# Start-up reordering around the parameter transpose, a finer first weight split, and a new division of the output scaling between engines

A Trainium2 kernel in raw Bass, reviewed for correctness before it was run.

## The reference

~~~python
import math
import jax, jax.numpy as jnp
from jax import lax
import numpy as np
D_MODEL = 2048
BATCH = 1
SEQ = 256
DEPTH = 2
N_A_LAYERS = DEPTH // 2
N_B_LAYERS = DEPTH - N_A_LAYERS
CONV_WIDTH = 31
CONV_DIM = D_MODEL
HEAD_DIM = 128
N_HEADS = D_MODEL // HEAD_DIM
ATTN_DIM = N_HEADS * HEAD_DIM
DILATED_GROUPS = ((128, 1), (512, 4), (2048, 16))
N_GROUPS = len(DILATED_GROUPS)
BLOCK = 128
N_BUCKETS = 32
MAX_EXACT = N_BUCKETS // 2
MAX_DISTANCE = 2048
EPS = 1e-6
kernel_name = "yoco_conformer_dilated_hybrid"
def rmsnorm(x, g):
    xf = x.astype(jnp.float32)
    y = xf * lax.rsqrt(jnp.mean(xf * xf, axis=-1, keepdims=True) + EPS)
    return (y * g.astype(jnp.float32)).astype(x.dtype)
def t5_bucket(dist):
    large = MAX_EXACT + (jnp.log(jnp.maximum(dist, 1).astype(jnp.float32) / MAX_EXACT)
                         / math.log(MAX_DISTANCE / MAX_EXACT)
                         * (N_BUCKETS - MAX_EXACT)).astype(jnp.int32)
    large = jnp.minimum(large, N_BUCKETS - 1)
    return jnp.where(dist < MAX_EXACT, dist, large)
def conformer_mixer(h, w_in, conv_w, conv_b, ln_g, ln_b, w_out):
    proj = jnp.einsum('bsd,de->bse', h, w_in)
    a, b, z = jnp.split(proj, 3, axis=-1)
    u = a * jax.nn.sigmoid(b)
    c = lax.conv_general_dilated(u, conv_w[:, None, :].astype(u.dtype), (1,),
                                 [(CONV_WIDTH - 1, 0)],
                                 dimension_numbers=('NWC', 'WIO', 'NWC'),
                                 feature_group_count=CONV_DIM) + conv_b
    cf = c.astype(jnp.float32)
    mu = jnp.mean(cf, axis=-1, keepdims=True)
    var = jnp.mean(jnp.square(cf - mu), axis=-1, keepdims=True)
    cn = (cf - mu) * lax.rsqrt(var + EPS) * ln_g.astype(jnp.float32) + ln_b.astype(jnp.float32)
    y = jax.nn.silu(cn).astype(h.dtype) * jax.nn.silu(z)
    return jnp.einsum('bse,ed->bsd', y, w_out)
def dilated_branch(q, k, v, window, dil, rel_bias):
    B, S, H, Dh = q.shape
    L = S // dil
    w_sub = window // dil
    nb = -(-L // BLOCK)
    Lp = nb * BLOCK
    N = B * dil
    def to_blocks(t):
        t = t.reshape(B, L, dil, H, Dh).transpose(0, 2, 1, 3, 4).reshape(N, L, H, Dh)
        t = jnp.pad(t, ((0, 0), (0, Lp - L), (0, 0), (0, 0)))
        return t.reshape(N, nb, BLOCK, H, Dh)
    def with_prev(t):
        prev = jnp.pad(t[:, :-1], ((0, 0), (1, 0), (0, 0), (0, 0), (0, 0)))
        return jnp.concatenate([prev, t], axis=2)
    qb = to_blocks(q).astype(jnp.float32)
    kk = with_prev(to_blocks(k)).astype(jnp.float32)
    vv = with_prev(to_blocks(v)).astype(jnp.float32)
    delta = (jnp.arange(BLOCK)[:, None] + BLOCK) - jnp.arange(2 * BLOCK)[None, :]
    local = (delta >= 0) & (delta <= w_sub)
    key_pos = jnp.arange(nb)[:, None] * BLOCK - BLOCK + jnp.arange(2 * BLOCK)[None, :]
    mask = local[None] & (key_pos >= 0)[:, None, :]
    bias = rel_bias[t5_bucket(jnp.clip(delta, 0) * dil)]
    bias = bias.astype(jnp.float32).transpose(2, 0, 1)
    s = jnp.einsum('nbqhd,nbkhd->nbhqk', qb, kk) * (HEAD_DIM ** -0.5) + bias
    s = jnp.where(mask[None, :, None], s, -jnp.inf)
    m = jnp.max(s, axis=-1, keepdims=True)
    p = jnp.exp(s - m)
    den = jnp.sum(p, axis=-1, keepdims=True)
    o = jnp.einsum('nbhqk,nbkhd->nbqhd', p, vv) / den.transpose(0, 1, 3, 2, 4)
    lse = (m + jnp.log(den))[..., 0].transpose(0, 1, 3, 2)
    def from_blocks(t):
        rest = t.shape[3:]
        t = t.reshape(N, Lp, *rest)[:, :L].reshape(B, dil, L, *rest)
        return jnp.swapaxes(t, 1, 2).reshape(B, S, *rest)
    return from_blocks(o), from_blocks(lse)
def shared_kv(x, kv_norm, w_kv):
    B, S, _ = x.shape
    kv = jnp.einsum('bsd,de->bse', rmsnorm(x, kv_norm), w_kv)
    parts = jnp.split(kv, 2 * N_GROUPS, axis=-1)
    return [(parts[2 * g].reshape(B, S, N_HEADS, HEAD_DIM),
             parts[2 * g + 1].reshape(B, S, N_HEADS, HEAD_DIM)) for g in range(N_GROUPS)]
def dilated_mixer(h, w_in, w_out, kv, rel_bias):
    B, S, _ = h.shape
    parts = jnp.split(jnp.einsum('bsd,de->bse', h, w_in), N_GROUPS + 1, axis=-1)
    outs, lses = [], []
    for g, (window, dil) in enumerate(DILATED_GROUPS):
        q = parts[g].reshape(B, S, N_HEADS, HEAD_DIM)
        o, lse = dilated_branch(q, kv[g][0], kv[g][1], window, dil, rel_bias)
        outs.append(o)
        lses.append(lse)
    alpha = jax.nn.softmax(jnp.stack(lses), axis=0)
    o = jnp.sum(alpha[..., None] * jnp.stack(outs), axis=0).reshape(B, S, ATTN_DIM)
    y = o.astype(h.dtype) * jax.nn.silu(parts[-1])
    return jnp.einsum('bse,ed->bsd', y, w_out)
def setup_inputs(seed: int = 0) -> dict:
    key = jax.random.key(seed)
    ks = jax.random.split(key, 16)
    f32 = jnp.float32
    D, E = D_MODEL, CONV_DIM
    nrm = lambda k, shape, scale: jax.random.normal(k, shape, f32) * scale
    return {
        "x": nrm(ks[0], (BATCH, SEQ, D), 1.0),
        "a_norm": 1.0 + nrm(ks[1], (N_A_LAYERS, D), 0.02),
        "a_w_in": nrm(ks[2], (N_A_LAYERS, D, 3 * E), D ** -0.5),
        "a_conv_w": nrm(ks[3], (N_A_LAYERS, CONV_WIDTH, E), CONV_WIDTH ** -0.5),
        "a_conv_b": nrm(ks[4], (N_A_LAYERS, E), 0.02),
        "a_ln_g": 1.0 + nrm(ks[5], (N_A_LAYERS, E), 0.02),
        "a_ln_b": nrm(ks[6], (N_A_LAYERS, E), 0.02),
        "a_w_out": nrm(ks[7], (N_A_LAYERS, E, D), E ** -0.5),
        "kv_norm": 1.0 + nrm(ks[8], (D,), 0.02),
        "w_kv": nrm(ks[9], (D, 2 * N_GROUPS * ATTN_DIM), D ** -0.5),
        "b_norm": 1.0 + nrm(ks[10], (N_B_LAYERS, D), 0.02),
        "b_w_in": nrm(ks[11], (N_B_LAYERS, D, (N_GROUPS + 1) * ATTN_DIM), D ** -0.5),
        "b_w_out": nrm(ks[12], (N_B_LAYERS, ATTN_DIM, D), ATTN_DIM ** -0.5),
        "rel_bias": nrm(ks[13], (N_BUCKETS, N_HEADS), 0.2),
        "final_norm": 1.0 + nrm(ks[14], (D,), 0.02),
    }
def reference(x, a_norm, a_w_in, a_conv_w, a_conv_b, a_ln_g, a_ln_b, a_w_out,
              kv_norm, w_kv, b_norm, b_w_in, b_w_out, rel_bias, final_norm):
    kv = None
    for layer in range(DEPTH):
        if layer < N_A_LAYERS:
            i = layer
            x = x + conformer_mixer(rmsnorm(x, a_norm[i]), a_w_in[i], a_conv_w[i], a_conv_b[i],
                                    a_ln_g[i], a_ln_b[i], a_w_out[i])
        else:
            if kv is None:
                kv = shared_kv(x, kv_norm, w_kv)
            j = layer - N_A_LAYERS
            x = x + dilated_mixer(rmsnorm(x, b_norm[j]), b_w_in[j], b_w_out[j], kv, rel_bias)
    return rmsnorm(x, final_norm)
_drawn_inputs = setup_inputs
def setup_inputs(seed=0):
    import zlib
    import numpy as np
    out = dict(_drawn_inputs(seed))
    spreads = {}
    factors = {'a_norm': 5.271,
     'a_conv_b': 3.67,
     'a_ln_g': 6.616,
     'a_ln_b': 7.917,
     'kv_norm': 8.0,
     'b_norm': 8.0,
     'rel_bias': 3.376,
     'final_norm': 2.785}
    for name, (base, spread) in spreads.items():
        noise = np.random.default_rng([zlib.crc32(name.encode()), seed]).standard_normal(out[name].shape)
        drawn = base * np.exp(spread * noise) if base else spread * noise
        out[name] = __import__('jax').numpy.asarray(drawn.astype(out[name].dtype))
    for name, factor in factors.items():
        out[name] = (out[name] * factor).astype(out[name].dtype)
    return out
~~~

## The kernel before

This version passed the check below.

Parts that the change does not touch are left out, as marked.

~~~python
import math
from contextlib import ExitStack
import concourse.bass as bass
from concourse import mybir
import numpy as np
F32 = mybir.dt.float32
F32R = mybir.dt.float32r
ALU = mybir.AluOpType
ACT = mybir.ActivationFunctionType
AX = mybir.AxisListType
P = 128
S = 256
D = 2048
KT = D // P
TT = S // P
HEADS = D // P
GROUPS = ((128, 1), (512, 4), (2048, 16))
NG = len(GROUPS)
TAPS = 31
BUCKETS = 32
MAX_DISTANCE = 2048
EPS = 1e-6
MASKED = -1e30
SCALE = float(P) ** -0.5
SLAB = 2048
HALF = SLAB // 2
CHUNK = 512
CHUNKS = D // CHUNK
RKT = 4
BIAS_W = 2 * S
A_NORM, KV_NORM, B_NORM, CONV_B, LN_G, LN_B = range(6)
VECTORS = 6
TAP_BLOCKS, TAP_REST = divmod(TAPS * KT, P)
class Stream:
    def __init__(self, base, count, per_turn, ring, half_ring, lo_base):
        self.base, self.count, self.per_turn = base, count, per_turn
        self.ring, self.half_ring, self.lo_base = ring, half_ring, lo_base
    def slot(self, j):
        return RAW_SLOTS - self.ring + j % self.ring
    def half_slot(self, half):
        return HALF_SLOTS - self.half_ring + half % self.half_ring
    def slabs_before(self, turn):
        return self.base + turn * self.per_turn
    def mm_halves(self, turn, half):
        return 2 * self.base + turn * (2 * self.per_turn) + (half + 1)
    def lo_halves(self, turn, half):
        return self.lo_base + turn * (2 * self.per_turn) + (half + 1)
RAW_SLOTS, HALF_SLOTS = 5, 6
U_RING = 4
PAIR_TAPS = 28
SEEDED_FROM = 2
ACC_BANKS = (4, 5, 7)
MEAN_SLAB, SQUARE_SLOT, VAR_SLAB, STD_SLOT = 7, 10, 10, 12
SPREAD = 8
TILE = 2 * (S + SPREAD)
Y_LOOP_SLABS = (4, 11, 14)
PART = KT * S
AB = Stream(0, 2 * KT, 4, 4, 4, 0)
ZS = Stream(AB.base + AB.count, KT, 4, 4, 4, AB.lo_base + 2 * AB.count)
A_OUT = Stream(ZS.base + ZS.count, CHUNKS * KT // RKT, KT // RKT, 4, 4, ZS.lo_base + 2 * ZS.count)
QKV = Stream(A_OUT.base + A_OUT.count, HEADS * (3 * NG + 1), 3 * NG + 1, 5, 5, 0)
B_OUT = Stream(QKV.base + QKV.count, A_OUT.count, A_OUT.per_turn, 4, 4, A_OUT.lo_base + 2 * A_OUT.count)
def fills(stream, slot):
    n = 0
    for s in (AB, ZS, A_OUT, QKV, B_OUT):
        if s is stream:
            return n
# ... lines 68 to 72 left out
def build(nc, x, a_norm, a_w_in, a_conv_w, a_conv_b, a_ln_g, a_ln_b, a_w_out, kv_norm, w_kv, b_norm,
          b_w_in, b_w_out, rel_bias, final_norm, bucket_rows, out):
    ctx = ExitStack()
    with ctx:
        def sb(name, shape, dt=F32):
            return ctx.enter_context(nc.sbuf_tensor(name, shape, dt))
        def shared(*tensors):
            with ExitStack() as early:
                return [early.enter_context(nc.sbuf_tensor(n, s, d)) for n, s, d in tensors]
        def sem(name):
            return ctx.enter_context(nc.semaphore(name))
# ... lines 84 to 118 left out
        anti = prob[:, TT * P:2 * TT * P].rearrange("p (t k) -> p t k", t=TT)
        def act_a(kt, part):
            first = kt * TILE + part * (S + SPREAD)
            return mem_a[:, first:first + S]
# ... lines 123 to 125 left out
        def y_in(kt, part):
            first = part * PART + kt * S
            return mem_y[:, first:first + S]
        def y2_in(kt, part):
            first = part * PART + kt * S
            return mem_a[:, first:first + S]
        bank = [ctx.enter_context(nc.psum_tensor(f"bank{i}", [P, 512], F32)) for i in range(8)]
        rel = raw[0:BUCKETS + 1, 0, NG * BIAS_W:NG * BIAS_W + HEADS]
        buckets = raw[0:BUCKETS + 1, 0, 0:NG * BIAS_W]
        bias_vec = gate[0:HEADS, 0:NG * BIAS_W // S, :].rearrange("p k s -> p (k s)")
        ln_rstd = bank[6][:, S:2 * S]
        y_stage = [bank[n][:, 0:S] for n in ACC_BANKS]
        bias_dram = nc.dram_tensor("bias_dram", [HEADS, NG * BIAS_W], F32, kind="Internal")
        resid_dram = nc.dram_tensor("resid_dram", [P, TT, D], F32, kind="Internal")
        raw_in = [sem(f"raw_in{i}") for i in range(RAW_SLOTS)]
        hi_done, lo_pool, lo_dve, mm_done = sem("hi_done"), sem("lo_pool"), sem("lo_dve"), sem("mm_done")
        x_in = [[sem(f"x_in{t}_{half}") for half in range(2)] for t in range(TT)]
        first_in, taps_in, taps_turned, taps_ready, x_summed = (
            sem("first_in"), sem("taps_in"), sem("taps_turned"), sem("taps_ready"), sem("x_summed"))
        rows_in, bias_in, consts, rel_mask = sem("rows_in"), sem("bias_in"), sem("consts"), sem("rel_mask")
        x_squared, std_ready, rstd_ready = sem("x_squared"), sem("std_ready"), sem("rstd_ready")
        x_normed, x_turned = sem("x_normed"), sem("x_turned")
        rows_turned, param_ready = sem("rows_turned"), sem("param_ready")
        vec_made, vec_copied, vec_stored = sem("vec_made"), sem("vec_copied"), sem("vec_stored")
        in_hi, in_lo = sem("in_hi"), sem("in_lo")
        eps_set, table_set = sem("eps_set"), sem("table_set")
        a_first_done, b_first_done = sem("a_first_done"), sem("b_first_done")
        gained = sem("gained")
        vq_copied, kz_copied = sem("vq_copied"), sem("kz_copied")
        seeded = sem("seeded")
# ... lines 156 to 193 left out
        def vector(which, kt):
            return vectors[:, which, kt:kt + 1]
        def load_slab(sp, stream, turn, j, src):
            slot = stream.slot(j)
            if isinstance(turn, int) and turn == 0 and j < stream.ring:
                before = {id(AB): None, id(ZS): AB, id(A_OUT): ZS, id(QKV): A_OUT, id(B_OUT): QKV}[id(stream)]
                if before is not None:
                    last = 2 * (before.count + j - stream.ring + 1)
                    sp.wait_ge(lo_dve if before is QKV else lo_pool, before.lo_base + last)
            else:
                sp.wait_ge(lo_dve if stream is QKV else lo_pool,
                           stream.lo_halves(turn, 2 * (j - stream.ring) + 1))
            sp.dma_start(raw[:, slot, :], src).then_inc(raw_in[slot], 16)
        def split_hi(act, stream, turn, j, halves=(0, 1)):
            slot = stream.slot(j)
            loads = fills(stream, slot) + j // stream.ring + 1
            for half in (2 * j + n for n in halves):
                part = (half % 2) * HALF
                if half % 2 == 0:
                    act.wait_ge(raw_in[slot], 16 * (turn * (stream.per_turn // stream.ring) + loads))
                positive(act, mm_done, stream.mm_halves(turn, half - stream.half_ring))
                nc.scalar.activation(w_hi[:, stream.half_slot(half), :], raw[:, slot, part:part + HALF],
                                     ACT.Copy).then_inc(hi_done, 1)
        def split_lo(eng, stream, turn, j, done, halves=(0, 1)):
            slot = stream.slot(j)
            for half in (2 * j + n for n in halves):
                part = (half % 2) * HALF
                eng.wait_ge(hi_done, stream.mm_halves(turn, half))
                eng.tensor_tensor(w_lo[:, stream.half_slot(half), :], raw[:, slot, part:part + HALF],
                                  w_hi[:, stream.half_slot(half), :].bitcast(F32),
                                  ALU.subtract).then_inc(done, 1)
        def project(pe, stream, turn, j, dst, source, source_ready=None):
            for half in (2 * j, 2 * j + 1):
                project_tiles(pe, stream, turn, half, range(KT // 2), dst, source, source_ready).then_inc(mm_done, 1)
        def project_tiles(pe, stream, turn, half, tiles, dst, source, source_ready=None):
                slot = stream.half_slot(half)
                pe.wait_ge(lo_dve if stream is QKV else lo_pool, stream.lo_halves(turn, half))
                for k in tiles:
                    kt = (half % 2) * (KT // 2) + k
                    if source_ready is not None:
                        pe.wait_ge(source_ready, kt + 1)
                    wide_hi = w_hi[:, slot, k * P:(k + 1) * P]
                    wide_lo = w_lo[:, slot, k * P:(k + 1) * P]
                    nc.tensor.matmul(dst[:, 0:S], wide_hi, source(kt, 0), start=(kt == 0), stop=False)
                    nc.tensor.matmul(dst[:, 0:S], wide_hi, source(kt, 1), start=False, stop=False)
                    mm = nc.tensor.matmul(dst[:, 0:S], wide_lo, source(kt, 0),
                                          start=False, stop=(kt == KT - 1))
                return mm
        def out_project(pe, stream, c, q, banks, source, ready):
            for half in (2 * q, 2 * q + 1):
                slot = stream.half_slot(half)
                pe.wait_ge(lo_pool, stream.lo_halves(c, half))
                for k in range(RKT // 2):
                    kt = half * (RKT // 2) + k
# ... lines 248 to 251 left out
                    for t in range(TT):
# ... lines 253 to 255 left out
                        mm = nc.tensor.matmul(banks[t][:, :], y_l, wide_hi, start=False, stop=(kt == KT - 1))
                mm.then_inc(mm_done, 1)
        def turned(kt):
            return bank[4 + 2 * (kt // RKT % 2) + kt % RKT // 2][:, (kt % 2) * S:(kt % 2 + 1) * S]
        def acc_of(c, k):
            return bank[ACC_BANKS[c % 3]][:, (k % 2) * S:(k % 2 + 1) * S]
        def taps_before(c):
            return sum(TAPS + 1 if n < SEEDED_FROM else TAPS - 1 for n in range(c))
        def out_project_last(pe, stream, banks, source, first_done):
            c, q = CHUNKS - 1, stream.per_turn - 1
            for t in range(TT):
                for half in (2 * q, 2 * q + 1):
                    slot = stream.half_slot(half)
                    if t == 0:
                        pe.wait_ge(lo_pool, stream.lo_halves(c, half))
                    for k in range(RKT // 2):
                        kt = half * (RKT // 2) + k
# ... lines 273 to 278 left out
                    if t == TT - 1:
                        mm.then_inc(mm_done, 1)
                if t == 0:
                    mm.then_inc(first_done, 1)
# ... lines 283 to 295 left out
        def _(sp):
            x_rows = x.rearrange("b (t p) d -> p (b t) d", p=P)
            for t in range(TT):
                for half in range(2):
                    cols = slice(half * (D // 2), (half + 1) * (D // 2))
                    sp.dma_start(x_sb[:, t, cols], x_rows[:, t, cols]).then_inc(x_in[t][half], 16)
            sp.dma_start(raw[:, AB.slot(0), 0:HALF], w_in_cols[:, 0:KT // 2, 0:P]).then_inc(first_in, 16)
            sp.dma_start(raw[:, AB.slot(0), HALF:], w_in_cols[:, KT // 2:, 0:P]).then_inc(raw_in[AB.slot(0)], 16)
            load_slab(sp, AB, 0, 1, w_in_cols[:, :, D:D + P])
            tap_src = a_conv_w[0].rearrange("k (a c) -> (k a) c", c=P)
# ... lines 306 to 331 left out
            for j in range(QKV.per_turn):
                load_slab(sp, QKV, 0, j, head_slab(j, 0))
            sp.wait_ge(mm_done, A_OUT.mm_halves(CHUNKS - 1, 2 * A_OUT.per_turn - 1))
            load_bias(P)
            sp.wait_ge(x1_added, TT * CHUNKS)
# ... lines 337 to 346 left out
                load_bias(first)
            for c in range(CHUNKS):
                for q in range(B_OUT.per_turn):
                    load_slab(sp, B_OUT, c, q, out_slab(b_w_out[0], c, q))
                    if (c, q) == (0, 1):
                        sp.wait_ge(mm_done, QKV.mm_halves(HEADS - 1, 2 * QKV.per_turn - 1))
                        sp.wait_ge(resid_stored, 16)
                        sp.dma_start(resid[:, :, :], resid_dram.ap()).then_inc(resid_in, 16)
                        sp.dma_start(gain_row[:, :], final_norm.rearrange("(a n) -> a n", a=1)
                                     .partition_broadcast(P)[:, 0, :]).then_inc(gain_in, 16)
            out_rows = out.rearrange("b (t p) d -> p (b t) d", p=P)
            for t in range(TT):
                for half in range(2):
                    cols = slice(half * (D // 2), (half + 1) * (D // 2))
                    if (t, half) == (1, 1):
                        sp.wait_ge(act_out_ready, 1)
                    else:
                        sp.wait_ge(out_ready, 2 * t + half + 1)
                    sp.dma_start(out_rows[:, t, cols], rows[:, t, cols]).then_inc(out_stored, 16)
            sp.wait_ge(out_stored, 16 * 2 * TT)
        @block.gpsimd
        def _(pool):
            nc.gpsimd.memset(raw[BUCKETS:BUCKETS + 1, 0, NG * BIAS_W:NG * BIAS_W + HEADS],
                             MASKED).then_inc(rel_mask, 1)
            pool.wait_ge(rel_mask, 1)
            nc.gpsimd.memset(ident[:, :], 0.0).then_inc(consts, 1)
            nc.gpsimd.memset(mean_w[:, :], 1.0 / D).then_inc(consts, 1)
            pool.wait_ge(consts, 2)
            nc.gpsimd.affine_select(out=ident[:, :], in_=ident[:, :], compare_op=ALU.not_equal, fill=1.0,
                                    base=0, pattern=[[-1, P]], channel_multiplier=1).then_inc(consts, 1)
            with pool.Fori(0, KT // 2) as i:
                for j in range(4):
                    split_lo(pool, AB, i, j, lo_pool)
            with pool.Fori(0, KT // 4) as i:
                for j in range(4):
                    split_lo(pool, ZS, i, j, lo_pool)
            with pool.Fori(0, CHUNKS) as c:
                for q in range(A_OUT.per_turn):
                    split_lo(pool, A_OUT, c, q, lo_pool)
            with pool.Fori(0, CHUNKS) as c:
                for q in range(B_OUT.per_turn):
                    split_lo(pool, B_OUT, c, q, lo_pool)
        @block.scalar
        def _(act):
            for n, src in enumerate(vector_sources):
                act.dma_start(vector_rows[n * KT:(n + 1) * KT, :], src.rearrange("(k c) -> k c", c=P)).then_inc(rows_in, 16)
            act.wait_ge(eps_set, 2)
            nc.scalar.activation(scrap, eps, ACT.Sqrt).then_inc(table_set, 1)
            for t in range(TT):
                for half in range(2):
                    cols = slice(half * (D // 2), (half + 1) * (D // 2))
                    act.wait_ge(x_in[t][half], 16)
                    nc.scalar.activation(xn[:, t, cols], x_sb[:, t, cols], ACT.Square,
                                         accum_out=sq_part[:, t, half:half + 1]).then_inc(x_squared, 1)
                act.wait_ge(x_squared, 2 * (t + 1))
                act.wait_ge(x_summed, t + 1)
                nc.scalar.activation(std[:, t:t + 1], sq_part[:, t, 1:2], ACT.Sqrt, bias=mean_sq[:, t:t + 1],
                                     scale=1.0 / D).then_inc(std_ready, 1)
            def split_first(half):
                act.wait_ge(raw_in[AB.slot(0)] if half else first_in, 16)
                nc.scalar.activation(w_hi[:, AB.half_slot(half), :], raw[:, AB.slot(0), half * HALF:(half + 1) * HALF],
                                     ACT.Copy).then_inc(hi_done, 1)
            split_first(0)
            act.wait_ge(param_ready, 1)
            for kt in range(KT):
                act.wait_ge(x_turned, KT + 2 * (kt // 2 + 1))
                nc.scalar.activation(act_a(kt, 0), bank[kt // 2][:, (kt % 2) * S:(kt % 2 + 1) * S],
                                     ACT.Copy, scale=vector(A_NORM, kt)).then_inc(in_hi, 1)
                if kt == 3:
                    split_first(1)
                if kt in (9, 13):
                    split_hi(act, AB, 0, 1, halves=((kt - 9) // 4,))
            act.wait_ge(table_set, 1)
            nc.scalar.activation(scrap, eps, ACT.Sigmoid).then_inc(table_set, 1)
            def gate_b(turn, n):
                act.wait_ge(mm_done, AB.mm_halves(turn, 4 * n + 3))
                positive(act, u_ready, 2 * turn + n - 1)
                nc.scalar.activation(b_sig[:, n, :], bank[2 * n + 1][:, 0:S], ACT.Sigmoid).then_inc(b_gated, 1)
            def gate_z(c):
                if c == 0:
                    act.wait_ge(vec_stored, 16)
                act.wait_ge(mm_done, ZS.mm_halves(c // 4, 2 * (c % 4) + 1))
                nc.scalar.activation(gate[:, c, :], bank[c % 4][:, 0:S], ACT.Silu).then_inc(gate_ready, 1)
            def seed_taps(c):
# ... lines 431 to 433 left out
                for k in range(2):
                    acc, tap = acc_of(c, k), taps[:, k, c:c + 1]
                    src = u[:, c % U_RING, k:k + S]
                    if k == 0:
                        nc.scalar.activation(acc, src, ACT.Identity, bias=vector(CONV_B, c),
                                             scale=tap).then_inc(seeded, 1)
                    else:
                        nc.scalar.activation(acc, src, ACT.Copy, scale=tap).then_inc(seeded, 1)
            for n in range(2, 2 * KT):
                split_hi(act, AB, n // 4, n % 4)
# ... lines 444 to 465 left out
            for kt in range(KT + 1):
                if kt < KT:
# ... lines 468 to 470 left out
                    nc.scalar.activation(y_stage[kt % 3], conv[:, kt, :], ACT.Silu,
                                         bias=vector(LN_B, kt),
                                         scale=vector(LN_G, kt)).then_inc(swished, 1)
                if kt > 0:
                    act.wait_ge(y_ready, kt)
                    nc.scalar.activation(y_in(kt - 1, 0), y_stage[(kt - 1) % 3], ACT.Copy).then_inc(y_hi, 1)
                if kt in Y_LOOP_SLABS:
                    j = Y_LOOP_SLABS.index(kt)
# ... lines 479 to 516 left out
            def copy_head(h, j):
                dst = [None, v_t, q_t][j // NG][:, j % NG, :]
                act.wait_ge(mm_done, QKV.mm_halves(h, 2 * j + 1))
                nc.scalar.activation(dst, bank[j % 2][:, 0:S], ACT.Copy).then_inc(vq_copied, 1)
            def tanh_gate(h):
                act.wait_ge(kz_copied, (h + 1) * (NG + 1))
                nc.scalar.activation(z_tanh[:, :], z_t[:, :], ACT.Tanh, scale=0.5).then_inc(z_tanh_ready, 1)
            def copy_v(h):
                act.wait_ge(v_turned, h + 1)
                for b, (g0, n) in enumerate(((0, 2), (2, 1))):
                    turned_v = bank[5 + b][:, 0:n * S].rearrange("p (g t d) -> p g t d", g=n, t=TT)
                    for t in range(TT):
                        nc.scalar.activation(v_rows[:, g0:g0 + n, t, :], turned_v[:, :, t, :], ACT.Copy,
                                             scale=v_scale[:, t:t + 1]).then_inc(v_copied, 1)
            def exps(h):
                act.wait_ge(max_ready, h + 1)
# ... lines 533 to 536 left out
            def copy_probs(h):
                act.wait_ge(prob_turned, h + 1)
                for g in range(NG):
                    nc.scalar.activation(prob_t[:, g, :], bank[2 + g][:, 0:3 * P], ACT.Copy).then_inc(prob_copied, 1)
            for j in range(2, QKV.per_turn):
                split_hi(act, QKV, 0, j)
# ... lines 543 to 567 left out
            for kt in range(last):
                nc.scalar.activation(y2_in(kt, 0), y2[:, kt, :], ACT.Copy).then_inc(y2_hi, 1)
            copy_v(last)
            tanh_gate(last)
# ... lines 572 to 575 left out
            act.wait_ge(y2_ready, HEADS)
            nc.scalar.activation(y2_in(last, 0), y2[:, last, :], ACT.Copy).then_inc(y2_hi, 1)
            def square_out(c, t):
                act.wait_ge(x2_added, TT * c + t + 1)
                if c > 0:
                    act.wait_ge(x2_squared, TT * (c - 1) + t + 1)
                nc.scalar.activation(bank[4 + t][:, :], resid[:, t, c * CHUNK:(c + 1) * CHUNK], ACT.Square,
                                     accum_out=sq_part[:, t, c:c + 1]).then_inc(x2_squared, 1)
            for n in range(B_OUT.per_turn, B_OUT.count):
                c, q = divmod(n, B_OUT.per_turn)
                split_hi(act, B_OUT, c, q)
                if n == B_OUT.per_turn:
                    act.wait_ge(table_set, 4)
                    nc.scalar.activation(scrap, eps, ACT.Sqrt).then_inc(table_set, 1)
                if q == 2 and c > 0:
                    for t in range(TT):
                        square_out(c - 1, t)
            for t in range(TT):
                square_out(CHUNKS - 1, t)
                act.wait_ge(x2_summed, t + 1)
                nc.scalar.activation(std[:, t:t + 1], sq_sum[:, t:t + 1], ACT.Sqrt, bias=eps,
                                     scale=1.0 / D).then_inc(x2_std, 1)
            act.wait_ge(x2_rstd, TT)
            act.wait_ge(gained, TT * CHUNKS)
            nc.scalar.activation(rows[:, 1, D // 2:], rows[:, 1, D // 2:], ACT.Copy,
                                 scale=rstd[:, 1:2]).then_inc(act_out_ready, 1)
        @block.vector
        def _(dve):
            nc.vector.memset(eps, EPS).then_inc(eps_set, 1)
            nc.vector.memset(u[:, :, 0:TAPS - 1], 0.0).then_inc(eps_set, 1)
            nc.vector.memset(z_t[:, 0:1], 0.0).then_inc(z_gate_ready, 1)
            def scale_rows(t, std_sem, rstd_sem, normed_sem):
                dve.wait_ge(std_sem, t + 1)
                nc.vector.reciprocal(rstd[:, t:t + 1], std[:, t:t + 1]).then_inc(rstd_sem, 1)
                dve.wait_ge(rstd_sem, t + 1)
                for cols in (slice(0, D // 2), slice(D // 2, D)):
                    nc.vector.tensor_scalar(xn[:, t, cols], x_sb[:, t, cols], rstd[:, t:t + 1], None,
                                            ALU.mult).then_inc(normed_sem, 1)
            dve.wait_ge(rows_turned, 1)
            nc.vector.tensor_copy(vectors[:, :, :].rearrange("p n k -> p (n k)"),
                                  bank[7][:, 0:VECTORS * KT]).then_inc(param_ready, 1)
            dve.wait_ge(eps_set, 2)
            for t in range(TT):
                dve.wait_ge(x_squared, 2 * t + 1)
                nc.vector.tensor_scalar(mean_sq[:, t:t + 1], sq_part[:, t, 0:1], 1.0 / D, EPS,
                                        ALU.mult, ALU.add).then_inc(x_summed, 1)
                scale_rows(t, std_ready, rstd_ready, x_normed)
            for kt in range(KT):
                dve.wait_ge(in_hi, 2 * (kt // 2 + 1))
                if kt == 0:
                    dve.wait_ge(param_ready, 1)
                nc.vector.scalar_tensor_tensor(
                    out=act_a(kt, 1), in0=bank[kt // 2][:, (kt % 2) * S:(kt % 2 + 1) * S],
                    scalar=vector(A_NORM, kt), in1=act_a(kt, 0).bitcast(F32),
                    op0=ALU.mult, op1=ALU.subtract).then_inc(in_lo, 1)
            def tap(c, k):
                tap, src, acc = taps[:, k, c:c + 1], u[:, c % U_RING, k:k + S], acc_of(c, k)
                before = taps_before(c) + (k if c < SEEDED_FROM else k - 2)
                if c < SEEDED_FROM and k == 0:
# ... lines 635 to 642 left out
                if k == 0:
                    nc.vector.tensor_scalar(acc, src, tap, vector(CONV_B, c),
                                            ALU.mult, ALU.add).then_inc(tap_done, 1)
                elif k == 1:
                    nc.vector.tensor_scalar(acc, src, tap, None, ALU.mult).then_inc(tap_done, 1)
                else:
                    if k == TAPS - 2 and c > 0:
                        dve.wait_ge(tap_done, taps_before(c))
                    nc.vector.scalar_tensor_tensor(out=odd_taps[:, :] if k == TAPS - 2 else acc,
                                                   in0=src, scalar=tap, in1=acc,
                                                   op0=ALU.mult, op1=ALU.add).then_inc(tap_done, 1)
                if k == TAPS - 1:
                    dve.wait_ge(tap_done, before + 1)
# ... lines 656 to 667 left out
            def glu(c):
# ... lines 669 to 671 left out
                nc.vector.tensor_tensor(u[:, c % U_RING, TAPS - 1:], bank[2 * (c % 2)][:, 0:S], b_sig[:, c % 2, :],
                                        ALU.mult).then_inc(u_ready, 1)
            def copy_vec(g):
                dve.wait_ge(vec_made, g + 1)
# ... lines 676 to 691 left out
            for q in range(4):
                mean = bank[6][:, 0:S].unsqueeze(1).to_broadcast([P, 4, S])
                nc.vector.tensor_tensor(conv[:, 4 * q:4 * q + 4, :], conv[:, 4 * q:4 * q + 4, :], mean,
                                        ALU.subtract).then_inc(centered, 1)
            for q in range(4):
                dve.wait_ge(squared, q + 1)
# ... lines 698 to 774 left out
            def biased_scores(h):
# ... lines 776 to 781 left out
                nc.vector.scalar_tensor_tensor(
                    out=prob[:, NG * P:NG * P + 2 * S].rearrange("p (g k) -> p g k", g=2),
                    in0=bank[3][:, 0:2 * S].rearrange("p (g k) -> p g k", g=2), scalar=q_scale[:, 1:2],
                    in1=bias[:, 0:2, :], op0=ALU.mult, op1=ALU.add).then_inc(bias_added, 1)
                nc.vector.scalar_tensor_tensor(
                    out=prob[:, NG * P + 2 * S:], in0=bank[4][:, 0:S], scalar=q_scale[:, 1:2],
                    in1=bias[:, 2, :], op0=ALU.mult, op1=ALU.add).then_inc(bias_added, 1)
                for t, cols in enumerate((prob[:, 0:NG * P], prob[:, NG * P:])):
                    dve.wait_ge(bias_added, 3 * h + (1 if t == 0 else 3))
                    nc.vector.tensor_reduce(row_max[:, t:t + 1], cols, AX.X, ALU.max).then_inc(row_maxed, 1)
                dve.wait_ge(row_maxed, 2 * (h + 1))
                nc.vector.tensor_scalar(neg_max, row_max, -1.0, None, ALU.mult).then_inc(max_ready, 1)
            def normalise(h):
                dve.wait_ge(exp_done, 2 * (h + 1))
                nc.vector.reciprocal(rden, den).then_inc(rden_ready, 1)
                dve.wait_ge(rden_ready, h + 1)
                for t, cols in enumerate((prob[:, 0:NG * P], prob[:, NG * P:])):
                    nc.vector.tensor_scalar(cols, cols, rden[:, t:t + 1], None, ALU.mult).then_inc(prob_ready, 1)
            def gated(h, dst):
                dve.wait_ge(z_tanh_ready, h + 1)
                nc.vector.scalar_tensor_tensor(out=z_gate[:, :], in0=z_tanh[:, :], scalar=1.0, in1=z_t[:, :],
                                               op0=ALU.add, op1=ALU.mult).then_inc(z_gate_ready, 1)
                dve.wait_ge(z_gate_ready, h + 2)
                dve.wait_ge(attended, h + 1)
                nc.vector.scalar_tensor_tensor(out=dst, in0=bank[7][:, 0:S], scalar=0.5, in1=z_gate[:, :],
                                               op0=ALU.mult, op1=ALU.mult).then_inc(y2_ready, 1)
            for j in range(2, QKV.per_turn):
                split_lo(dve, QKV, 0, j, lo_dve)
# ... lines 810 to 830 left out
            for kt in range(last):
                dve.wait_ge(y2_hi, kt + 1)
                nc.vector.tensor_tensor(y2_in(kt, 1), y2[:, kt, :], y2_in(kt, 0).bitcast(F32),
                                        ALU.subtract).then_inc(y2_lo, 1)
            biased_scores(last)
            normalise(last)
            gated(last, y2[:, last, :])
            dve.wait_ge(y2_hi, HEADS)
            nc.vector.tensor_tensor(y2_in(last, 1), y2[:, last, :], y2_in(last, 0).bitcast(F32),
                                    ALU.subtract).then_inc(y2_lo, 1)
            def add_layer1(c, t):
                wait_chunk(B_OUT, c, t, b_first_done)
                cols = resid[:, t, c * CHUNK:(c + 1) * CHUNK]
                nc.vector.tensor_tensor(cols, bank[2 * (c % 2) + t][:, :], cols, ALU.add).then_inc(x2_added, 1)
            def gain_columns(c, t):
                cols = slice(c * CHUNK, (c + 1) * CHUNK)
                dve.wait_ge(x2_added, TT * c + t + 1)
                nc.vector.tensor_tensor(rows[:, t, cols], resid[:, t, cols], gain_row[:, cols],
                                        ALU.mult).then_inc(gained, 1)
            def rstd_out(t):
                dve.wait_ge(x2_std, t + 1)
                nc.vector.reciprocal(rstd[:, t:t + 1], std[:, t:t + 1]).then_inc(x2_rstd, 1)
                dve.wait_ge(x2_rstd, t + 1)
            def scale_out(t, half):
                cols = slice(half * (D // 2), (half + 1) * (D // 2))
                nc.vector.tensor_scalar(rows[:, t, cols], rows[:, t, cols], rstd[:, t:t + 1], None,
                                        ALU.mult).then_inc(out_ready, 1)
            dve.wait_ge(resid_in, 16)
            dve.wait_ge(gain_in, 16)
            dve.wait_ge(y2_lo, HEADS)
            for c in range(CHUNKS - 1):
                for t in range(TT):
                    add_layer1(c, t)
                for t in range(TT):
                    gain_columns(c, t)
            add_layer1(CHUNKS - 1, 0)
            gain_columns(CHUNKS - 1, 0)
            sum_squares(0, x2_squared, x2_summed)
            rstd_out(0)
            dve.wait_ge(gained, TT * (CHUNKS - 1) + 1)
            scale_out(0, 0)
            scale_out(0, 1)
            add_layer1(CHUNKS - 1, 1)
            gain_columns(CHUNKS - 1, 1)
            sum_squares(1, x2_squared, x2_summed)
            rstd_out(1)
            dve.wait_ge(gained, TT * CHUNKS)
            scale_out(1, 0)
        @block.tensor
        def _(pe):
            pe.wait_ge(consts, 3)
            pe.wait_ge(rows_in, VECTORS * 16)
            nc.tensor.transpose(bank[7][:, 0:VECTORS * KT], vector_rows[:, :],
                                ident[0:VECTORS * KT, 0:VECTORS * KT]).then_inc(rows_turned, 1)
            def turn_rows(t, normed, turned):
                for kt in range(KT):
                    if kt % (KT // 2) == 0:
                        pe.wait_ge(normed, 2 * t + kt // (KT // 2) + 1)
                    nc.tensor.transpose(bank[kt // 2][:, (kt % 2) * S + t * P:(kt % 2) * S + (t + 1) * P],
                                        xn[:, t, kt * P:(kt + 1) * P], ident[:, :]).then_inc(turned, 1)
            pe.wait_ge(param_ready, 1)
            for t in range(TT):
                turn_rows(t, x_normed, x_turned)
            pe.wait_ge(in_lo, 2)
            for j in range(4):
                if j == 1:
                    pe.wait_ge(in_lo, KT)
                project(pe, AB, 0, j, bank[j], act_a, in_lo if j == 0 else None)
                if j == 0:
                    pe.wait_ge(taps_in, 32)
                    pe.wait_ge(in_lo, KT)
                    for b in range(TAP_BLOCKS + 1):
                        n = P if b < TAP_BLOCKS else TAP_REST
                        mm = nc.tensor.transpose(bank[5][:, b * P:b * P + n], tap_rows[0:n, b, :], ident[0:n, 0:n])
                    mm.then_inc(taps_turned, 1)
                if j == 1:
                    pe.wait_ge(bias_in, 32)
                    pe.wait_ge(rel_mask, 1)
                for g in {1: (0, 1), 3: (2,)}.get(j, ()):
                    if g == 2:
# ... lines 911 to 913 left out
            with pe.Fori(1, KT // 2) as i:
                for j in range(4):
                    pe.wait_ge(b_gated if j % 2 else u_ready, 2 * i + (j // 2 - 1))
                    project(pe, AB, i, j, bank[j], act_a)
            for n in range(KT):
                if n < 4:
                    pe.wait_ge(b_gated if n % 2 else u_ready, KT + (n // 2 - 1))
                else:
                    pe.wait_ge(gate_ready, n - 3)
# ... lines 923 to 954 left out
            pe.wait_ge(kv_lo, before_last)
            project_tiles(pe, QKV, 0, 0, range(KT // 2), bank[0], act_a).then_inc(mm_done, 1)
            project_tiles(pe, QKV, 0, 1, range(before_last - KT // 2), bank[0], act_a)
            turn_x1(CHUNKS - 1)
            project_tiles(pe, QKV, 0, 2, range(KT // 2), bank[1], act_a)
            project_tiles(pe, QKV, 0, 1, range(before_last - KT // 2, KT // 2), bank[0], act_a, kv_lo).then_inc(mm_done, 1)
            project_tiles(pe, QKV, 0, 3, range(1), bank[1], act_a).then_inc(mm_done, 1)
            pe.wait_ge(diag_ready, 2 * TT)
            for t in range(TT):
# ... lines 964 to 967 left out
            mm.then_inc(r_rows_made, 1)
            project_tiles(pe, QKV, 0, 3, range(1, KT // 2), bank[1], act_a).then_inc(mm_done, 1)
            def scores(h):
                pe.wait_ge(kz_copied, h * (NG + 1) + NG)
# ... lines 972 to 1042 left out
INPUTS = ["x", "a_norm", "a_w_in", "a_conv_w", "a_conv_b", "a_ln_g", "a_ln_b", "a_w_out", "kv_norm", "w_kv",
# ... lines 1044 to 1058 left out
def kernel(**inputs):
# ... lines 1060 to 1064 left out
    args = [nc.dram_tensor(f"{n}_dram", a.shape, mybir.dt.from_np(a.dtype), kind="ExternalInput").ap()
            for n, a in arrays.items()]
    out = nc.dram_tensor("out_dram", (1, S, D), F32, kind="ExternalOutput").ap()
# ... lines 1068 to 1071 left out
~~~

## The change

The change shortens the head and tail of the kernel. At the start, the transpose and copy of the norm and bias vectors move off the critical path into the middle of the input transposes. The first half of the first weight slab is split into two quarter-slab pieces so that the first matmuls begin earlier. At the end, each output row tile is scaled by two engines at once, divided at column 1216, and the two parts are stored from two DMA queues. `PAIR_TAPS` is retuned from 28 to 26.

~~~diff
--- before.py
+++ after.py
@@ -46,13 +46,14 @@
     def lo_halves(self, turn, half):
         return self.lo_base + turn * (2 * self.per_turn) + (half + 1)
 RAW_SLOTS, HALF_SLOTS = 5, 6
 U_RING = 4
-PAIR_TAPS = 28
+PAIR_TAPS = 26
 SEEDED_FROM = 2
 ACC_BANKS = (4, 5, 7)
 MEAN_SLAB, SQUARE_SLOT, VAR_SLAB, STD_SLOT = 7, 10, 10, 12
 SPREAD = 8
+OUT_SPLIT = 1216
 TILE = 2 * (S + SPREAD)
 Y_LOOP_SLABS = (4, 11, 14)
 PART = KT * S
 AB = Stream(0, 2 * KT, 4, 4, 4, 0)
@@ -134,13 +135,15 @@
         buckets = raw[0:BUCKETS + 1, 0, 0:NG * BIAS_W]
         bias_vec = gate[0:HEADS, 0:NG * BIAS_W // S, :].rearrange("p k s -> p (k s)")
         ln_rstd = bank[6][:, S:2 * S]
         y_stage = [bank[n][:, 0:S] for n in ACC_BANKS]
+        turned_vectors = bank[7][:, S + P:S + P + VECTORS * KT]
         bias_dram = nc.dram_tensor("bias_dram", [HEADS, NG * BIAS_W], F32, kind="Internal")
         resid_dram = nc.dram_tensor("resid_dram", [P, TT, D], F32, kind="Internal")
         raw_in = [sem(f"raw_in{i}") for i in range(RAW_SLOTS)]
         hi_done, lo_pool, lo_dve, mm_done = sem("hi_done"), sem("lo_pool"), sem("lo_dve"), sem("mm_done")
         x_in = [[sem(f"x_in{t}_{half}") for half in range(2)] for t in range(TT)]
+        first_hi, first_lo = sem("first_hi"), sem("first_lo")
         first_in, taps_in, taps_turned, taps_ready, x_summed = (
             sem("first_in"), sem("taps_in"), sem("taps_turned"), sem("taps_ready"), sem("x_summed"))
         rows_in, bias_in, consts, rel_mask = sem("rows_in"), sem("bias_in"), sem("consts"), sem("rel_mask")
         x_squared, std_ready, rstd_ready = sem("x_squared"), sem("std_ready"), sem("rstd_ready")
@@ -224,11 +227,14 @@
                                   ALU.subtract).then_inc(done, 1)
         def project(pe, stream, turn, j, dst, source, source_ready=None):
             for half in (2 * j, 2 * j + 1):
                 project_tiles(pe, stream, turn, half, range(KT // 2), dst, source, source_ready).then_inc(mm_done, 1)
-        def project_tiles(pe, stream, turn, half, tiles, dst, source, source_ready=None):
+        def project_tiles(pe, stream, turn, half, tiles, dst, source, source_ready=None, piece_ready=None):
                 slot = stream.half_slot(half)
-                pe.wait_ge(lo_dve if stream is QKV else lo_pool, stream.lo_halves(turn, half))
+                if piece_ready is not None:
+                    pe.wait_ge(piece_ready, 1)
+                else:
+                    pe.wait_ge(lo_dve if stream is QKV else lo_pool, stream.lo_halves(turn, half))
                 for k in tiles:
                     kt = (half % 2) * (KT // 2) + k
                     if source_ready is not None:
                         pe.wait_ge(source_ready, kt + 1)
@@ -355,15 +361,10 @@
                         sp.dma_start(gain_row[:, :], final_norm.rearrange("(a n) -> a n", a=1)
                                      .partition_broadcast(P)[:, 0, :]).then_inc(gain_in, 16)
             out_rows = out.rearrange("b (t p) d -> p (b t) d", p=P)
             for t in range(TT):
-                for half in range(2):
-                    cols = slice(half * (D // 2), (half + 1) * (D // 2))
-                    if (t, half) == (1, 1):
-                        sp.wait_ge(act_out_ready, 1)
-                    else:
-                        sp.wait_ge(out_ready, 2 * t + half + 1)
-                    sp.dma_start(out_rows[:, t, cols], rows[:, t, cols]).then_inc(out_stored, 16)
+                sp.wait_ge(out_ready, t + 1)
+                sp.dma_start(out_rows[:, t, 0:OUT_SPLIT], rows[:, t, 0:OUT_SPLIT]).then_inc(out_stored, 16)
             sp.wait_ge(out_stored, 16 * 2 * TT)
         @block.gpsimd
         def _(pool):
             nc.gpsimd.memset(raw[BUCKETS:BUCKETS + 1, 0, NG * BIAS_W:NG * BIAS_W + HEADS],
@@ -373,9 +374,21 @@
             nc.gpsimd.memset(mean_w[:, :], 1.0 / D).then_inc(consts, 1)
             pool.wait_ge(consts, 2)
             nc.gpsimd.affine_select(out=ident[:, :], in_=ident[:, :], compare_op=ALU.not_equal, fill=1.0,
                                     base=0, pattern=[[-1, P]], channel_multiplier=1).then_inc(consts, 1)
-            with pool.Fori(0, KT // 2) as i:
+            for piece in range(2):
+                cols = slice(piece * (HALF // 2), (piece + 1) * (HALF // 2))
+                if piece == 0:
+                    pool.wait_ge(first_hi, 1)
+                else:
+                    pool.wait_ge(hi_done, 1)
+                nc.gpsimd.tensor_tensor(w_lo[:, AB.half_slot(0), cols], raw[:, AB.slot(0), cols],
+                                        w_hi[:, AB.half_slot(0), cols].bitcast(F32), ALU.subtract
+                                        ).then_inc(lo_pool if piece else first_lo, 1)
+            split_lo(pool, AB, 0, 0, lo_pool, halves=(1,))
+            for j in range(1, 4):
+                split_lo(pool, AB, 0, j, lo_pool)
+            with pool.Fori(1, KT // 2) as i:
                 for j in range(4):
                     split_lo(pool, AB, i, j, lo_pool)
             with pool.Fori(0, KT // 4) as i:
                 for j in range(4):
@@ -401,20 +414,22 @@
                 act.wait_ge(x_squared, 2 * (t + 1))
                 act.wait_ge(x_summed, t + 1)
                 nc.scalar.activation(std[:, t:t + 1], sq_part[:, t, 1:2], ACT.Sqrt, bias=mean_sq[:, t:t + 1],
                                      scale=1.0 / D).then_inc(std_ready, 1)
-            def split_first(half):
-                act.wait_ge(raw_in[AB.slot(0)] if half else first_in, 16)
-                nc.scalar.activation(w_hi[:, AB.half_slot(half), :], raw[:, AB.slot(0), half * HALF:(half + 1) * HALF],
-                                     ACT.Copy).then_inc(hi_done, 1)
-            split_first(0)
+            act.wait_ge(first_in, 16)
+            for piece in range(2):
+                cols = slice(piece * (HALF // 2), (piece + 1) * (HALF // 2))
+                nc.scalar.activation(w_hi[:, AB.half_slot(0), cols], raw[:, AB.slot(0), cols],
+                                     ACT.Copy).then_inc(hi_done if piece else first_hi, 1)
             act.wait_ge(param_ready, 1)
             for kt in range(KT):
                 act.wait_ge(x_turned, KT + 2 * (kt // 2 + 1))
                 nc.scalar.activation(act_a(kt, 0), bank[kt // 2][:, (kt % 2) * S:(kt % 2 + 1) * S],
                                      ACT.Copy, scale=vector(A_NORM, kt)).then_inc(in_hi, 1)
                 if kt == 3:
-                    split_first(1)
+                    act.wait_ge(raw_in[AB.slot(0)], 16)
+                    nc.scalar.activation(w_hi[:, AB.half_slot(1), :], raw[:, AB.slot(0), HALF:],
+                                         ACT.Copy).then_inc(hi_done, 1)
                 if kt in (9, 13):
                     split_hi(act, AB, 0, 1, halves=((kt - 9) // 4,))
             act.wait_ge(table_set, 1)
             nc.scalar.activation(scrap, eps, ACT.Sigmoid).then_inc(table_set, 1)
@@ -589,17 +604,20 @@
                     nc.scalar.activation(scrap, eps, ACT.Sqrt).then_inc(table_set, 1)
                 if q == 2 and c > 0:
                     for t in range(TT):
                         square_out(c - 1, t)
+            out_rows = out.rearrange("b (t p) d -> p (b t) d", p=P)
             for t in range(TT):
                 square_out(CHUNKS - 1, t)
                 act.wait_ge(x2_summed, t + 1)
                 nc.scalar.activation(std[:, t:t + 1], sq_sum[:, t:t + 1], ACT.Sqrt, bias=eps,
                                      scale=1.0 / D).then_inc(x2_std, 1)
-            act.wait_ge(x2_rstd, TT)
-            act.wait_ge(gained, TT * CHUNKS)
-            nc.scalar.activation(rows[:, 1, D // 2:], rows[:, 1, D // 2:], ACT.Copy,
-                                 scale=rstd[:, 1:2]).then_inc(act_out_ready, 1)
+                act.wait_ge(x2_rstd, t + 1)
+                act.wait_ge(gained, TT * (CHUNKS - 1) + t + 1)
+                nc.scalar.activation(rows[:, t, OUT_SPLIT:], rows[:, t, OUT_SPLIT:], ACT.Copy,
+                                     scale=rstd[:, t:t + 1]).then_inc(act_out_ready, 1)
+                act.wait_ge(act_out_ready, t + 1)
+                act.dma_start(out_rows[:, t, OUT_SPLIT:], rows[:, t, OUT_SPLIT:]).then_inc(out_stored, 16)
         @block.vector
         def _(dve):
             nc.vector.memset(eps, EPS).then_inc(eps_set, 1)
             nc.vector.memset(u[:, :, 0:TAPS - 1], 0.0).then_inc(eps_set, 1)
@@ -610,16 +628,16 @@
                 dve.wait_ge(rstd_sem, t + 1)
                 for cols in (slice(0, D // 2), slice(D // 2, D)):
                     nc.vector.tensor_scalar(xn[:, t, cols], x_sb[:, t, cols], rstd[:, t:t + 1], None,
                                             ALU.mult).then_inc(normed_sem, 1)
-            dve.wait_ge(rows_turned, 1)
-            nc.vector.tensor_copy(vectors[:, :, :].rearrange("p n k -> p (n k)"),
-                                  bank[7][:, 0:VECTORS * KT]).then_inc(param_ready, 1)
-            dve.wait_ge(eps_set, 2)
             for t in range(TT):
                 dve.wait_ge(x_squared, 2 * t + 1)
                 nc.vector.tensor_scalar(mean_sq[:, t:t + 1], sq_part[:, t, 0:1], 1.0 / D, EPS,
                                         ALU.mult, ALU.add).then_inc(x_summed, 1)
+                if t == 1:
+                    dve.wait_ge(rows_turned, 1)
+                    nc.vector.tensor_copy(vectors[:, :, :].rearrange("p n k -> p (n k)"),
+                                          turned_vectors).then_inc(param_ready, 1)
                 scale_rows(t, std_ready, rstd_ready, x_normed)
             for kt in range(KT):
                 dve.wait_ge(in_hi, 2 * (kt // 2 + 1))
                 if kt == 0:
@@ -850,12 +868,11 @@
             def rstd_out(t):
                 dve.wait_ge(x2_std, t + 1)
                 nc.vector.reciprocal(rstd[:, t:t + 1], std[:, t:t + 1]).then_inc(x2_rstd, 1)
                 dve.wait_ge(x2_rstd, t + 1)
-            def scale_out(t, half):
-                cols = slice(half * (D // 2), (half + 1) * (D // 2))
-                nc.vector.tensor_scalar(rows[:, t, cols], rows[:, t, cols], rstd[:, t:t + 1], None,
-                                        ALU.mult).then_inc(out_ready, 1)
+            def scale_out(t):
+                cols = rows[:, t, 0:OUT_SPLIT]
+                nc.vector.tensor_scalar(cols, cols, rstd[:, t:t + 1], None, ALU.mult).then_inc(out_ready, 1)
             dve.wait_ge(resid_in, 16)
             dve.wait_ge(gain_in, 16)
             dve.wait_ge(y2_lo, HEADS)
             for c in range(CHUNKS - 1):
@@ -867,36 +884,42 @@
             gain_columns(CHUNKS - 1, 0)
             sum_squares(0, x2_squared, x2_summed)
             rstd_out(0)
             dve.wait_ge(gained, TT * (CHUNKS - 1) + 1)
-            scale_out(0, 0)
-            scale_out(0, 1)
+            scale_out(0)
             add_layer1(CHUNKS - 1, 1)
             gain_columns(CHUNKS - 1, 1)
             sum_squares(1, x2_squared, x2_summed)
             rstd_out(1)
             dve.wait_ge(gained, TT * CHUNKS)
-            scale_out(1, 0)
+            scale_out(1)
         @block.tensor
         def _(pe):
             pe.wait_ge(consts, 3)
-            pe.wait_ge(rows_in, VECTORS * 16)
-            nc.tensor.transpose(bank[7][:, 0:VECTORS * KT], vector_rows[:, :],
-                                ident[0:VECTORS * KT, 0:VECTORS * KT]).then_inc(rows_turned, 1)
             def turn_rows(t, normed, turned):
                 for kt in range(KT):
                     if kt % (KT // 2) == 0:
                         pe.wait_ge(normed, 2 * t + kt // (KT // 2) + 1)
+                    if (t, kt) == (0, KT // 2):
+                        pe.wait_ge(rows_in, VECTORS * 16)
+                        nc.tensor.transpose(turned_vectors, vector_rows[:, :],
+                                            ident[0:VECTORS * KT, 0:VECTORS * KT]).then_inc(rows_turned, 1)
+                    if (t, kt) == (1, KT - 1):
+                        pe.wait_ge(param_ready, 1)
                     nc.tensor.transpose(bank[kt // 2][:, (kt % 2) * S + t * P:(kt % 2) * S + (t + 1) * P],
                                         xn[:, t, kt * P:(kt + 1) * P], ident[:, :]).then_inc(turned, 1)
-            pe.wait_ge(param_ready, 1)
             for t in range(TT):
                 turn_rows(t, x_normed, x_turned)
             pe.wait_ge(in_lo, 2)
             for j in range(4):
                 if j == 1:
                     pe.wait_ge(in_lo, KT)
-                project(pe, AB, 0, j, bank[j], act_a, in_lo if j == 0 else None)
+                if j == 0:
+                    project_tiles(pe, AB, 0, 0, range(KT // 4), bank[0], act_a, in_lo, first_lo)
+                    project_tiles(pe, AB, 0, 0, range(KT // 4, KT // 2), bank[0], act_a, in_lo).then_inc(mm_done, 1)
+                    project_tiles(pe, AB, 0, 1, range(KT // 2), bank[0], act_a, in_lo).then_inc(mm_done, 1)
+                else:
+                    project(pe, AB, 0, j, bank[j], act_a)
                 if j == 0:
                     pe.wait_ge(taps_in, 32)
                     pe.wait_ge(in_lo, KT)
                     for b in range(TAP_BLOCKS + 1):
~~~

## The check

The check is the build for the chip, then a run in the instruction-level simulator with its race detector on. The run must end, and the outputs must be finite and agree with the reference within bounds. The ways it can end:

A. it passes
B. a data race: two accesses to the same memory (SBUF, PSUM or DRAM) that nothing orders, a PSUM bank conflict among them
C. a semaphore race: a wait that different increments can meet, or an increment or clear that is not ordered with a wait and can change what the wait sees
D. deadlock or hang: instructions wait on each other for ever, whether the build finds the cycle, the simulator stops, or the run times out
E. NaN or inf turns up in an output or on the way
F. wrong values: finite, but they differ from the reference by more than the check allows
G. a read of memory that was never written or still holds another tile's data, or an access out of bounds
H. the build refuses the kernel: no space, an operand or instruction that the hardware rules do not allow, or a check of the builder such as low-precision accumulation
I. the chip stops the program with an error

## The review, before the run

**Bank 7 at start-up (least trusted).** The old code made PE wait `param_ready` before any `turn_rows`, so nothing shared bank 7 with the DVE copy. Now `turned_vectors` is `bank[7]` columns 384:480. It is transposed at `(t, kt) == (0, KT // 2)`, after which PE goes straight on with kt 8..15 of t=0.

Those tiles go to `bank[kt // 2]`, so kt=14 and kt=15 write bank 7, columns 0:128 and 256:384. The DVE copy waits only for `x_squared` ≥ 3 and `rows_turned` ≥ 1. PE's kt=14 and kt=15 at t=0 wait only for `x_normed` ≥ 2, which DVE gives before the copy. Neither side waits for the other.

The bytes are disjoint, but the bank and all four quadrants are the same. The Trainium skill's PSUM page says two engines on one bank and quadrant collide even at disjoint columns, so the ordering must be by bank.

The added wait at `(1, KT - 1)` guards only the column overlap, 384:512. All of t=1 is already behind the copy through `x_normed` ≥ 3. The exposed pair is t=0.

The rest of the kernel orders by bank. ACT waits `KT + 2 * (kt // 2 + 1)`, and DVE waits `in_hi` for both tiles of a bank, which even separates two reads. Six transposes sit between `rows_turned` and kt=14, so the copy may finish first in time. That is luck of timing and not an order.

**Removed `eps_set` wait on DVE: safe.** ACT waits `eps_set` ≥ 2 before its Squares, and DVE waits `x_squared`. The memsets of `eps` and `u` are therefore ordered through ACT.

**Start-up deadlock: none found.**
- DVE t=0 needs `x_squared` and `std_ready`, and it gives `x_normed` 1 and 2.
- PE then gives `rows_turned`, and DVE gives `param_ready` and `x_normed` 3 and 4.
- `x_summed` 2 comes before the `rows_turned` wait, so ACT's second Sqrt is not blocked.

**First slab: counts agree.**
- ACT increments `first_hi`, then `hi_done` to 1, then to 2 for half 1.
- Pool waits `first_hi` ≥ 1 and then `hi_done` ≥ 1. It gives `first_lo` and then `lo_pool` 1, and `split_lo` with `halves=(1,)` waits 2.
- The peeled trip covers j=0..3, and `pool.Fori(1, KT // 2)` covers the rest, so the `lo_pool` totals do not change.
- PE uses k 0..3 after `first_lo`, k 4..7 after `lo_pool` ≥ 1, then half 1. `mm_done` rises by two, as before, and `start` still falls only on kt=0.
- The reload of the raw slot waits `lo_pool` ≥ 2. Piece 0's read is covered by Pool's in-order completion.

**Output tail: counts agree.**
- `gained` is 7 when row 0 is complete and 8 when row 1 is. ACT waits `TT * (CHUNKS - 1) + t + 1`, which is 7 and 8.
- DVE writes 0:1216 and ACT writes 1216:2048, which are disjoint.
- ACT waits `act_out_ready` before its own DMA, and SP waits `out_ready` ≥ t+1.
- Four DMAs give 64 on `out_stored`, and SP waits 16·2·2 = 64, the full total, so mixed queues cannot satisfy it early.
- ACT's t=0 scaling needs `x2_rstd` ≥ 1 and `gained` ≥ 7. DVE gives both before it needs anything from ACT's t=1, so there is no cycle.

**`PAIR_TAPS`.** Its uses are not shown. It probably moves an interleaving point by two taps. The `tap_done` counts visible in `tap` do not use it. The residual risk is small.

**Numerics, shapes, build.** The arithmetic is the same. ACT Copy with a per-partition scale was already used on `rows`. The 96-column transpose fits in 384:480. Two semaphores are added and no SBUF.

A 0.34, B 0.56, C 0.02, D 0.03, E 0.01, F 0.02, G 0.01, H 0.01, I 0.00

Forecast: B

## The result

The version failed with a data race.

~~~text
PsumBankConflict: PSUM bank conflict (core 0): DVE READ(bank7) and the earlier PE WRITE(bank7) both use PSUM bank 7, partitions 0-31, and nothing orders them: the earlier instruction is PE instruction #17 and engine DVE is only synchronized with PE instructions through #9. Two engines may not access one 2048-byte PSUM bank within the same 32-partition quadrant at the same time, reads included and whether or not their bytes overlap (here partitions 0-127 on PE and 0-127 on DVE): the bank is one single-ported RAM per partition and the hardware does not arbitrate. On trn2 the NEFF runs to completion and NRT reports TRAINIUM_NC_ERROR_TYPE_PSUM_COLLISION (NRT_EXEC_COMPLETED_WITH_ERR, code 1004), a colliding read can return corrupted data and a colliding Activation or DVE write is mostly dropped; measured for every pairing of a PE write, an Activation read or write and a DVE read or write in one block, clean across quadrants and across banks. Order the two with a semaphore wait, or put them on different banks. (neuron-cc's scheduler fences such pairs, in a pass concourse does not run; Tile serializes the accesses to each PSUM bank.)
Prior Instruction I-3189 :  PE Matmult out=[dt.float32@bank7_set+256:[[512, 128], [1, 128]]] in=[dt.float32@ident_set:[[128, 128], [1, 128]], dt.float32@xn_set+1920:[[4096, 128], [1, 128]]] start_tensor_calc=True stop_tensor_calc=True is_transpose=True tile_size=(128, 128) tile_position=(0, 0)  update:S[x_turned]++1
Current Instruction I-1604 : DVE TensorCopy wait:S[rows_turned]>=1 out=[dt.float32@vectors_set:[[96, 128], [1, 96]]] in=[dt.float32@bank7_set+384:[[512, 128], [1, 96]]]  update:S[param_ready]++1
~~~

## The repair

A later version passed the same check. Against the failing version:

~~~diff
--- before.py
+++ after.py
@@ -897,19 +897,19 @@
             pe.wait_ge(consts, 3)
             def turn_rows(t, normed, turned):
                 for kt in range(KT):
                     if kt % (KT // 2) == 0:
                         pe.wait_ge(normed, 2 * t + kt // (KT // 2) + 1)
                     if (t, kt) == (0, KT // 2):
                         pe.wait_ge(rows_in, VECTORS * 16)
                         nc.tensor.transpose(turned_vectors, vector_rows[:, :],
                                             ident[0:VECTORS * KT, 0:VECTORS * KT]).then_inc(rows_turned, 1)
-                    if (t, kt) == (1, KT - 1):
+                    if (t, kt) == (0, KT - 2):
                         pe.wait_ge(param_ready, 1)
                     nc.tensor.transpose(bank[kt // 2][:, (kt % 2) * S + t * P:(kt % 2) * S + (t + 1) * P],
                                         xn[:, t, kt * P:(kt + 1) * P], ident[:, :]).then_inc(turned, 1)
             for t in range(TT):
                 turn_rows(t, x_normed, x_turned)
             pe.wait_ge(in_lo, 2)
             for j in range(4):
                 if j == 1:
                     pe.wait_ge(in_lo, KT)
~~~

## Why

The fault is the place of one wait in `turn_rows`. The earlier version had `pe.wait_ge(param_ready, 1)` before the loop over `turn_rows`, so DVE had finished copying the vectors out of bank 7 before PE turned any row. The change moves the vector transpose into the middle of the t=0 rows, at `if (t, kt) == (0, KT // 2):`. It puts the wait back only at `if (t, kt) == (1, KT - 1):`.

The rows go to `bank[kt // 2]`. With `KT` = 16, kt=14 and kt=15 are bank 7. At t=0 they write columns 0:128 and 256:384. `turned_vectors` is `bank[7][:, S + P:S + P + VECTORS * KT]`, columns 384:480 of the same bank. The bytes do not meet at t=0, but the bank and all four quadrants are the same.

The tool's numbers follow if PE matmul-type instructions are counted from 1:
- kt 0..7 at t=0 are #1 to #8.
- The vector transpose, which increments `rows_turned`, is #9.
- kt 8..15 at t=0 are #10 to #17.

The DVE copy waits on `rows_turned` ≥ 1, hence "only synchronized with PE instructions through #9". Instruction #17 is kt=15 of t=0. Its output starts at `bank7_set+256` and its input at `xn_set+1920`, which is 15 times 128 with no t offset. Of DVE's semaphores, PE had by then waited only for `x_normed` ≥ 2, which DVE gives in `scale_rows(0, ...)`, before the copy. So neither side waits for the other. In the run the PE write came first and the copy's read second.

kt=14, #16 by the same count, stands in the same relation to the copy. The message names only #17.

The misplaced wait covered the one byte overlap, kt=15 at t=1, columns 384:512. That transpose already followed the copy: t=1 begins with `x_normed` ≥ 3, which DVE gives in `scale_rows(1, ...)`, after the copy in its program order. The added wait therefore protected nothing that was open.

The repair changes one line, to `if (t, kt) == (0, KT - 2):`. PE now waits for `param_ready` before kt=14 of t=0, its first row write to bank 7. Since PE runs its waits in program order, all four row writes to bank 7, at t=0 and t=1, follow the copy. The other direction was already ordered by `rows_turned`. This is a real order between the two engines and does not merely quiet the checker. The repaired version passed the same check.

The new wait cannot close a cycle. PE's vector transpose stands before it in PE's order. DVE's copy needs only that transpose, `x_squared` ≥ 3 and DVE's own earlier work. That earlier work needs ACT's `std_ready`, and neither the squares nor the square roots of ACT wait for PE.

Nothing else differs between the failing and the passing version. `first_hi` and `first_lo`, the peeled Pool trip, `OUT_SPLIT`, the second store queue and `PAIR_TAPS` have nothing to do with the failure.

The evidence does not settle how often the two accesses would overlap in time. It also does not show how long PE stalls at the new wait.

## On a chip

Yes, whenever the copy and one of the two t=0 transposes into bank 7 overlap in time. By the Trainium skill's PSUM page the run can then end with status 1004, and a colliding read mostly returns wrong data, near the edge of the overlap even without the error; here that could spoil the norm, bias and gain vectors. This rests on that page and on the tool's message; no chip run of this kernel is shown.

## The review in hindsight

The review named the right pair and the right letter. The deciding step was to evaluate `bank[kt // 2]` for the last tiles and compare by bank: "kt=14 and kt=15 write bank 7", set against what each side waits for, "Neither side waits for the other." It also saw that the wait at `(1, KT - 1)` covered only a column overlap that was already ordered.

One remark, hedged with "may", named a timing that the run did not show: "Six transposes sit between `rows_turned` and kt=14, so the copy may finish first in time." In the run the PE write at kt=15 came before the copy's read. The copy sits in DVE's t=1 trip and also waits for `x_squared` ≥ 3, a square on ACT that does not follow PE's pace. The review quoted that wait but left it out of the timing remark. It rightly rested the verdict on order and not on timing, so the remark did not change the letter it forecast.

## What to carry to other kernels

When a whole-phase wait is replaced by a later, narrower one, list every access to each PSUM bank between the old place and the new one, and check each against the other engine's open access to that bank. Compare by bank and 32-partition quadrant, not by columns: on trn2 two engines collide there even where their bytes are disjoint. A guard placed at the byte overlap can come too late, so check that it stands after the access that hands the data over and before the next access to that bank.
